# A change to a kernel

A Trainium2 kernel in Tile. Each change is traced through the code before it is run; then its result is given, and at the end why.

## The inputs

From the reference program:

~~~python
D_MODEL = 1024
BATCH = 1
SEQ = 512
DEPTH = 2
DEC_BATCH = 8
DEC_SEQ = 4
PAST_LEN = 2048
PAGE_SIZE = 128
HEAD_DIM = 64
N_MIXERS = 2
N_A_LAYERS = (DEPTH + 1) // 2
N_B_LAYERS = DEPTH // 2
WINDOWS = (128, 512, 2048)
DILATIONS = (1, 4, 16)
N_GROUPS = 3
GROUP_HEADS = 4
A_HEADS = N_GROUPS * GROUP_HEADS
A_KEYS = WINDOWS[0] // DILATIONS[0] + 1
A_QKV = 3 * A_HEADS * HEAD_DIM
A_OUT = GROUP_HEADS * HEAD_DIM
Q_BLOCK = 128
N_MEM = 256
MEM_HEADS = 4
MEM_W = MEM_HEADS * HEAD_DIM
RWKV_W = 3 * D_MODEL // 4
RWKV_HEADS = RWKV_W // HEAD_DIM
LORA_DECAY = 64
LORA_A = 64
C_SHIFT = 3 * RWKV_W + LORA_DECAY + LORA_A
GN_EPS = 64e-5
A_GATE = A_OUT + MEM_W
A_IN = A_QKV + MEM_W + A_GATE
B_GATE = RWKV_W + MEM_W
B_IN = C_SHIFT + MEM_W + B_GATE
N_BUCKETS = 32
MAX_DISTANCE = WINDOWS[-1]
RMS_EPS = 1e-6
NEG_INF = -1e30
SCALE = HEAD_DIM ** -0.5
kernel_name = "hybrid_dilated_rwkv7_memory_decoder_step"
~~~

The reference program's inputs, by name, type and shape:

~~~text
x_prompt: float32 [1, 512, 1024]
x_sample: float32 [8, 4, 1024]
mem_prompt: float32 [1, 256, 1024]
cache_mem_kv: float32 [2, 8, 256, 2, 4, 64]
cache_win0: float32 [1, 8, 128, 2, 4, 64]
cache_win1: float32 [1, 8, 512, 2, 4, 64]
cache_win2: float32 [1, 8, 2048, 2, 4, 64]
state_wkv: float32 [1, 8, 12, 64, 64]
state_shift: float32 [1, 8, 2432]
norm_pre: float32 [2, 1024]
norm_post: float32 [2, 1024]
norm_mem: float32 [2, 1024]
w_mem_kv: float32 [2, 1024, 512]
rel_bias: float32 [32, 12]
w_in_a: float32 [1, 1024, 3072]
w_out_a: float32 [1, 512, 1024]
w_in_b: float32 [1, 1024, 3712]
w_out_b: float32 [1, 1024, 1024]
rwkv_mu: float32 [1, 2432]
rwkv_w0: float32 [1, 768]
rwkv_w_up: float32 [1, 64, 768]
rwkv_a0: float32 [1, 768]
rwkv_a_up: float32 [1, 64, 768]
rwkv_k_k: float32 [1, 768]
rwkv_k_a: float32 [1, 768]
rwkv_r_k: float32 [1, 12, 64]
rwkv_ln_w: float32 [1, 768]
rwkv_ln_b: float32 [1, 768]
~~~

## The kernel

This version passes the check below. Parts that the changes do not touch are left out, as marked.

~~~python
import math
from contextlib import ExitStack
import numpy as np
import concourse.bass as bass
import concourse.bacc as bacc
import concourse.tile as tile
from concourse import mybir
import concourse.bass_utils as bass_utils
F32 = mybir.dt.float32
F32R = mybir.dt.float32r
AF = mybir.ActivationFunctionType
ALU = mybir.AluOpType
AX = mybir.AxisListType
PSUM = bass.MemoryType.PSUM
DRAM = bass.MemoryType.DRAM
TMPB = 7
PD = 2
RADD = (0, 3, 6)
GORDER = (8, 9, 0, 1, 2, 3, 6, 7, 4, 5)
FILL = (1, 1, 0, 0)
HB = 2
KB = 4
CCB = 5
SAMP = (2, 5, 9)
YB = (((0, 8), (8, 16)),) * 2 + (((0, 8), (8, 12), (12, 16)),)
CR = ((0, 8), (8, 16), (16, 17))
QO = (0, 2, 1, 3)
NT = 544
HF = 272
HALF = (slice(0, HF), slice(HF, NT))
SCALE = 0.125
NEG = -1e30
N_BUCKETS, MAX_DISTANCE = 32, 2048
GORD = (1, 2, 0)
def _bucket(dist):
    dist = np.asarray(dist)
    exact = N_BUCKETS // 2
    d = np.maximum(dist, 1).astype(np.float32)
    large = exact + (np.log(d / np.float32(exact)) / np.float32(math.log(MAX_DISTANCE / exact))
                     * np.float32(N_BUCKETS - exact)).astype(np.int32)
    return np.where(dist < exact, dist, np.minimum(large, N_BUCKETS - 1))
def _constants():
    c = {}
    c["ident"] = np.eye(128, dtype=np.float32)
    c["flip"] = np.ascontiguousarray(np.eye(128, dtype=np.float32)[::-1])
    ohp = np.zeros((33, 9, 256), np.float32)
    for m in range(9):
        for x in range(255):
            n = 127 - x
            if m < 7:
                k, dil = 4 * n + (3 - m), 1
            elif m == 7:
                k, dil = n, 4
            else:
                k, dil = (n // 4 if n % 4 == 0 else -1), 16
            if 0 <= k <= 128:
                ohp[_bucket(dil * k), m, x] = 1.0
            else:
                ohp[32, m, x] = 1.0
    c["ohp"] = ohp.reshape(33, 9 * 256)
    ohs = np.zeros((32, 4, 1248), np.float32)
    bad = np.zeros((8, 4, 1248), np.float32)
    for t in range(4):
        for j, dil in enumerate((4, 16)):
            for r in range(512):
                if r % 4 == t:
                    ohs[_bucket(dil * (128 - r // 4)), t, j * 512 + r] = 1.0
                else:
# ... lines 69 to 105 left out
    same = np.tile(st // 4 == tt // 4, (1, 2))
    c["mk"] = np.tile(mk, (4, 1))
    c["mks"] = np.tile(mk * same, (4, 1))
    m = np.ones((128, NT), np.float32)
    m[:, 0:512:32] = 0.0
    m[:, 512::4] = 0.0
    c["scanm"] = m
    c["smask"] = np.tile((st // 4 == np.arange(8)[None, :]).astype(np.float32), (4, 1))
# ... lines 114 to 116 left out
    c["ind2"] = np.repeat(np.eye(2, dtype=np.float32), 64, 0)
    return c
_CONST = _constants()
PV = {}
_n = 0
for _name, _w in (("pre0", 8), ("pre1", 8), ("post0", 8), ("post1", 8), ("mem0", 8), ("mem1", 8),
                  ("mu", 19), ("w0", 6), ("a0", 6), ("kk", 6), ("ka", 6), ("rk", 6), ("lnw", 6), ("lnb", 6)):
    PV[_name] = slice(_n, _n + _w)
    _n += _w
NPV = _n
class Ctx:
    pass
def _device(tc, I, O):
    nc = tc.nc
    es = ExitStack()
    def pool(stack, name, bufs=1, space=None, side=None):
        kw = {} if space is None else {"space": space}
        if side is not None:
            kw["side"] = side
        return stack.enter_context(tc.tile_pool(name=name, bufs=bufs, reuse_waits="tile", **kw))
# ... lines 137 to 141 left out
    pdr = es.enter_context(tc.tile_pool(name="dr", bufs=1, space=DRAM))
    psum, otag, p1s = [None], ["o"], []
    def ps_mm(name):
        return psum[0].tile([128, 512], F32, tag="mm", bufs=2, name=name)
    def ps_t(name):
        return psum[0].tile([128, 512], F32, tag="t", bufs=2, name=name)
    def ps_q(name):
        return psum[0].tile([128, 512], F32, tag="q" if p1s else "t", bufs=1 if p1s else 2, name=name)
    def ps_o(name):
        return psum[0].tile([128, 512], F32, tag=otag[0], bufs=1, name=name)
    def ps_s(name):
        return psum[0].tile([128, 1024], F32, tag="s", bufs=1, name=name)
    def ps_c(tag, name, bufs=1):
        return psum[0].tile([128, 512], F32, tag=tag, bufs=bufs, name=name)
    p0 = ExitStack()
    psum[0] = pool(p0, "ps0", 1, PSUM)
    ident = pc.tile([128, 128], F32, name="ident")
    pv = pc.tile([128, NPV], F32, name="pv")
    ones = pc.tile([128, 128], F32, name="ones")
    hmask = pc.tile([128, 4], F32, name="hmask")
    sel = pc.tile([128, 16], F32, name="sel")
    mhalf = pc.tile([128, 1], F32, name="mhalf")
    nc.vector.memset(ones, 1.0)
    nc.vector.memset(mhalf, -0.5)
    def vec(name, j):
        s = PV[name]
        return pv[:, s.start + j:s.start + j + 1]
    def split_piece(src, name, hl=None, lo_eng=nc.gpsimd):
        raw = pw.tile([128, 512], F32, tag="raw", bufs=3, name=f"raw_{name}")
        nc.sync.dma_start(raw, src)
        if hl is None:
            hi = pw.tile([128, 512], F32R, tag="hi", bufs=HB, name=f"hi_{name}")
            lo = pw.tile([128, 512], F32R, tag="lo", bufs=HB, name=f"lo_{name}")
        else:
            hi, lo = hl
        nc.scalar.copy(hi, raw)
        lo_eng.tensor_tensor(lo, raw, hi.bitcast(F32), ALU.subtract)
        return hi, lo
    def split_w(src, name, hl=None):
        return [split_piece(src[:, i * 512:i * 512 + 512], f"{name}{i}", hl and hl(i)) for i in range(2)]
    def mm1(ps, hi, lo, xh, xl, n, first, last):
        nc.tensor.matmul(ps[:, :n], hi, xh, start=first, stop=False)
        nc.tensor.matmul(ps[:, :n], lo, xh, start=False, stop=False)
        nc.tensor.matmul(ps[:, :n], hi, xl, start=False, stop=last)
    def mm3(ps, w, k0, xh, xl, nk, n):
        for kt in range(nk):
            hi, lo = w[(k0 + kt) // 4]
            ws = slice((k0 + kt) % 4 * 128, (k0 + kt) % 4 * 128 + 128)
            mm1(ps, hi[:, ws], lo[:, ws], xh[:, kt, :n], xl[:, kt, :n], n, kt == 0, kt == nk - 1)
    def add_squares(acc, sq, n, first, last):
        for i in (0, 256, 128) if n > 256 else (0, 128):
            w = min(128, n - i)
            nc.tensor.matmul(acc[0:w, i // 128:i // 128 + 1], sq[:, i:i + w], ones[:, 0:1],
                             start=first and i == 0, stop=last and i == 128)
    def rstd_of(acc, n, bank, name, out=None):
        nb = (n + 127) // 128
        rv = pn.tile([128, 2, 3], F32, tag="rv", name=f"rv_{name}")
# ... lines 199 to 205 left out
        rvx = pn.tile([128, 3, 128], F32, tag="rvx", bufs=1, name=f"rvx_{name}")
# ... lines 207 to 211 left out
        if out is None:
            return ps[:, :n]
        nc.scalar.copy(out, ps[:, :n])
    rs = {1: [px.tile([128, HF], F32, name=f"rs1{h}") for h in range(2)]}
    def xg_tiles(name):
        t = pxg.tile([128, 4, 8, HF], F32R, tag="xg", name=name)
        return [(t[:, 2 * h], t[:, 2 * h + 1]) for h in range(2)]
    kT, vM = {}, {}
    rsm = px.tile([128, 256], F32, name="rsm")
    def memory_in(l, pm, hl=None):
        if hl is None:
            hl = pm.tile([128, 2, 8, 256], F32R, name=f"mhl{l}")
        mh, ml = hl[:, 0], hl[:, 1]
        sq = []
        for i in range(2):
            m = pm.tile([128, 4, 256], F32, tag="mraw", bufs=2 - l, name=f"mraw{l}{i}")
            nc.sync.dma_start(m, I["mem"][:, 4 * i:4 * i + 4])
            for k in range(4):
                kt = 4 * i + k
                nc.scalar.activation(mh[:, kt], m[:, k], AF.Copy, scale=vec(f"mem{l}", kt))
                nc.vector.scalar_tensor_tensor(ml[:, kt], m[:, k], vec(f"mem{l}", kt), mh[:, kt].bitcast(F32),
                                               ALU.mult, ALU.subtract)
            if l == 0:
                nc.scalar.activation(m, m, AF.Square)
                sq.append(m)
        if l == 0:
            nc.vector.tensor_tensor(sq[0], sq[0], sq[1], ALU.add)
            acc = ps_q("ssm")
            for k in range(4):
                add_squares(acc, sq[0][:, k], 256, k == 0, k == 3)
            rstd_of(acc, 256, ps_q, "m", rsm)
        return mh, ml
    def memory_kv(l, mh, ml, pm, kvpool):
        kT[l] = kvpool.tile([128, 2, 256], F32, name=f"mkT{l}")
        vM[l] = kvpool.tile([128, 2, 256], F32, name=f"mvM{l}")
        for mt in range(4):
# ... lines 248 to 252 left out
            else:
                dst = pm.tile([128, 256], F32, tag="mvT", bufs=2, name=f"mvT{l}{mt}")
# ... lines 255 to 265 left out
    rs[0] = [pk0.tile([128, HF], F32, name=f"rs0{h}") for h in range(2)]
    SB = pk0.tile([128, 1152], F32, name="SB")
    SN = pk0.tile([128, 2, 96], F32, name="SN")
    pl = pool(p0, "l0", 1)
    qbd = pl.tile([128, 3, 2, 8, 32], F32, name="qbd")
    kn = pl.tile([128, 3, 2, 32], F32, name="kn")
    vn = pl.tile([32, 3, 256], F32, name="vn")
    o = pl.tile([128, 4, NT], F32, name="o0")
    pq = pool(pqs, "qkv", 1)
    vt = [pq.tile([128, 4, 256], F32, name=f"vt{g}") for g in range(3)]
    xg = xg_tiles("xg0")
    def proj(wsrc, name, evac, w=None):
        w = w or split_w(wsrc, name)
        ps = [ps_mm(f"{name}h{h}") for h in range(2)]
        for i, (hi, lo) in enumerate(w):
            for h in range(2):
                for k in range(4):
                    ws, kt = slice(k * 128, k * 128 + 128), 4 * i + k
                    mm1(ps[h], hi[:, ws], lo[:, ws], xg[h][0][:, kt, :], xg[h][1][:, kt, :], HF, kt == 0, kt == 7)
                if i:
                    evac(h, ps[h])
    nc.sync.dma_start(pv, I["pv"])
    first, sums = [], []
    with ExitStack() as pro:
        pm = pool(pro, "x", 1)
        for h in range(2):
            x = [pm.tile([128, 4, HF], F32, name=f"x{h}{i}") for i in range(2)]
            sq = []
            for i in range(2):
                nc.sync.dma_start(x[i], I["x"][h][:, 4 * i:4 * i + 4])
                if h == 0:
                    first.append(split_piece(I["w_in_a"][18][:, i * 512:i * 512 + 512], f"a18{i}", lo_eng=nc.vector))
                for k in range(4):
                    kt = 4 * i + k
                    nc.scalar.activation(xg[h][0][:, kt], x[i][:, k], AF.Copy, scale=vec("pre0", kt))
                    nc.vector.scalar_tensor_tensor(xg[h][1][:, kt], x[i][:, k], vec("pre0", kt),
                                                   xg[h][0][:, kt].bitcast(F32), ALU.mult, ALU.subtract)
                sq.append(pm.tile([128, 4, HF], F32, tag="sq", bufs=2, name=f"sq{h}{i}"))
                if i:
                    nc.scalar.activation(sq[i], x[i], AF.Square)
                else:
                    nc.gpsimd.tensor_tensor(sq[i], x[i], x[i], ALU.mult)
            sums.append(sq[0])
            nc.vector.tensor_tensor(sq[0], sq[0], sq[1], ALU.add)
            nc.vector.tensor_tensor(sq[0][:, 0:2], sq[0][:, 0:2], sq[0][:, 2:4], ALU.add)
            if h == 0:
                nc.sync.dma_start(ident, I["ident"])
        for j in range(2):
            def evac(h, ps, j=j):
                nc.vector.tensor_copy(o[:, 2 + j, HALF[h]], ps[:, :HF])
# ... lines 316 to 326 left out
    def qkv_column(kind, g, f):
        t = pq.tile([128, 4, 136], F32, tag="qkv"[kind], bufs=(6, KB, 2)[kind], name=f"t{kind}{g}{f}")
        def evac(h, ps):
            nc.vector.tensor_tensor(
                t[:, :, h * 68:h * 68 + 68].rearrange("p c i -> p i c"),
                ps[:, :HF].rearrange("p (i c) -> p i c", c=4),
                rs[0][h].rearrange("p (i c) -> p i c", c=4), ALU.mult)
# ... lines 334 to 336 left out
        if kind == 0:
            for hh in range(2):
                r = slice(64 * hh, 64 * hh + 64)
                s = (2 * f + hh) * 4
                nc.gpsimd.tensor_copy(qbd[r, g, f, :, s:s + 4], t[r, :, 128:136].rearrange("p t b -> p b t"))
            return
        nc.sync.dma_start(O["win"][kind - 1, g, f], t)
        if kind == 1:
            nc.gpsimd.tensor_copy(kn[:, g, f, :].rearrange("p (t b) -> p t b", b=8), t[:, :, 128:136])
            return
        pt = ps_t(f"vt{g}{f}")
        for c in range(4):
            nc.tensor.transpose(pt[:, c * 128:c * 128 + 128], t[:, c, 0:128], ident)
        nc.scalar.copy(vt[g][:, :, f * 128:f * 128 + 128], pt.rearrange("p (c d) -> p c d", c=4))
        vs = pq.tile([128, 4, 8], F32, tag="vs", bufs=2, name=f"vs{g}{f}")
# ... lines 352 to 355 left out
    QD = [slice(32 * b4, 32 * b4 + 32) for b4 in range(4)]
    def cross(l, qm, o, o0, pcache, pool):
        for f in range(2):
            for qb in range(4):
                n = f"x{l}{f}{qb}"
                if l:
                    S = [ps_t(f"S{n}{hh}") for hh in range(2)]
                else:
                    S = ps_s(f"S{n}")
                    S = [S[:, 0:512], S[:, 512:1024]]
# ... lines 366 to 369 left out
                P = pool.tile([128, 2, 256], F32, tag="xP", name=f"P{n}")
                m1 = pool.tile([128, 8], F32, tag="xm", name=f"m{n}")
# ... lines 372 to 374 left out
                for hh in range(2):
                    nc.scalar.activation(P[:, hh], S[hh][:, 0:256], AF.Exp, bias=m1[:, 2 + hh:3 + hh], scale=SCALE,
                                         accum_out=m1[:, 4 + hh:5 + hh])
                nc.vector.reciprocal(m1[:, 6:8], m1[:, 4:6])
                for hh in range(2):
                    nc.vector.tensor_scalar(P[:, hh], P[:, hh], m1[:, 6 + hh:7 + hh], None, ALU.mult)
                pt = ps_mm(f"pt{n}") if l else ps_c("so", f"pt{n}")
                for j in range(4):
                    nc.tensor.transpose(pt[:, j * 128:j * 128 + 128], P[:, j // 2, (j % 2) * 128:(j % 2) * 128 + 128], ident)
                PT = pool.tile([128, 4, 128], F32, tag="xPT", name=f"PT{n}")
# ... lines 385 to 392 left out
        xq = pool.tile([128, 2, 8, 32], F32, tag="xq", bufs=1, name=f"xq{l}")
# ... lines 394 to 399 left out
        for bg in range(2):
            n = f"y{l}{bg}"
            S = (ps_t if l else ps_s)(f"S{n}")
            kx = []
            for i in range(2):
                t = pcache.tile([128, 1024], F32, tag="cc", bufs=2 if l else CCB, name=f"kx{n}{i}")
# ... lines 406 to 412 left out
            P = pool.tile([128, 2, 256], F32, tag="xP", name=f"P{n}")[:, 0]
            m1 = pool.tile([128, 4], F32, tag="ym", name=f"m{n}")
            nc.vector.tensor_reduce(m1[:, 0:1], S[:, 0:256], AX.X, ALU.max)
            nc.vector.tensor_scalar(m1[:, 1:2], m1[:, 0:1], -SCALE, None, ALU.mult)
            nc.scalar.activation(P, S[:, 0:256], AF.Exp, bias=m1[:, 1:2], scale=SCALE, accum_out=m1[:, 2:3])
            nc.vector.reciprocal(m1[:, 3:4], m1[:, 2:3])
            nc.vector.tensor_scalar(P, P, m1[:, 3:4], None, ALU.mult)
            pt = ps_t(f"pt{n}") if l else ps_c("so", f"pt{n}")
            for j in range(2):
                nc.tensor.transpose(pt[:, j * 128:j * 128 + 128], P[:, j * 128:j * 128 + 128], ident)
            PT = pool.tile([128, 4, 128], F32, tag="xPT", name=f"PT{n}")[:, 0:2]
# ... lines 424 to 426 left out
            for i in range(2):
                t = pcache.tile([128, 1024], F32, tag="cc", bufs=2 if l else CCB, name=f"vx{n}{i}")
# ... lines 429 to 435 left out
            om = pool.tile([128, 4, 64], F32, tag="yom", name=f"om{n}")
            nc.vector.tensor_tensor(om, po[:, 0:256].rearrange("p (h d) -> p h d", h=4),
                                    hmask[:, :, None].to_broadcast([128, 4, 64]), ALU.mult)
            pt = ps_t(f"sel{n}") if l else ps_c("so", f"sel{n}")
            for f in range(2):
                nc.tensor.matmul(pt[:, f * 16:f * 16 + 16], om[:, 2 * f:2 * f + 2, :].rearrange("p h d -> p (h d)"), sel,
# ... lines 442 to 448 left out
    def cc(name):
        return pcache.tile([128, 1024], F32, tag="cc", bufs=CCB, name=name)
# ... lines 451 to 457 left out
    PB = pb_pool.tile([128, 4, 9 * 128], F32, tag="PB", bufs=1, name="PB")
    with ExitStack() as pro:
        pm = pool(pro, "bias", 1)
        ohp = pm.tile([33, 9 * 256], F32, name="ohp")
        rel = pm.tile([33, 12], F32, name="rel")
# ... lines 463 to 465 left out
        bv = pm.tile([4, 9 * 256], F32, name="bv")
# ... lines 467 to 470 left out
        bd = pdr.tile([4, 9 * 256], F32, name="bd")
        nc.sync.dma_start(bd, bv)
        flip = pm.tile([128, 128], F32, name="flip")
        nc.sync.dma_start(flip, I["flip"])
        for h in range(4):
            s = bd[h:h + 1, :]
            rb = pm.tile([128, 9 * 128], F32, tag="rb", bufs=2, name=f"rb{h}")
# ... lines 478 to 483 left out
        ohs = pm.tile([128, 1248], F32, name="ohs")
        bad = pm.tile([32, 1248], F32, name="bad")
        negsel = pm.tile([32, 256], F32, name="negsel")
        rel4 = pm.tile([128, 12], F32, name="rel4")
        dt4 = pm.tile([128, 4], F32, name="dt4")
        lg = pm.tile([128, 3, 4, 8, 4], F32, name="lg")
# ... lines 490 to 509 left out
    def attention(f, pat):
        q, k = [qkv[0, g, f] for g in range(3)], [qkv[1, g, f] for g in range(3)]
        for c in range(4):
            po = ps_o(f"o{f}{c}")
            for hh in range(2):
# ... lines 515 to 517 left out
                S = ps_s(f"S{n}")
# ... lines 519 to 521 left out
                P = pat.tile([128, 768], F32, tag="P", bufs=2, name=f"P{n}")
                m1 = pat.tile([128, 4], F32, tag="m", bufs=2, name=f"m{n}")
# ... lines 524 to 527 left out
                nc.vector.tensor_reduce(m1[:, 0:1], P, AX.X, ALU.max, negate=True)
                nc.scalar.activation(P, P, AF.Exp, bias=m1[:, 0:1], scale=1.0, accum_out=m1[:, 1:2])
                nc.vector.reciprocal(m1[:, 2:3], m1[:, 1:2])
                nc.vector.tensor_scalar(P, P, m1[:, 2:3], None, ALU.mult)
                PT = pat.tile([128, 6, 128], F32, tag="PT", bufs=2, name=f"PT{n}")
# ... lines 533 to 547 left out
    sP = [pst.tile([128, 1248], F32, name=f"sP{bg}") for bg in range(2)]
    def sample_keys(bg):
        for j in range(2):
            kc = [cc(f"kc{bg}{j}{b4}").rearrange("p (f r) -> p f r", f=2) for b4 in range(4)]
            for b4 in range(4):
                nc.sync.dma_start(kc[b4], I["kc"][4 * bg + b4, j])
            pt = ps_c("so", f"sA{bg}{j}")
            for f in range(2):
                for b4 in range(4):
# ... lines 557 to 561 left out
        nc.sync.dma_start(kc0, I["kc0"][4 * bg:4 * bg + 4].rearrange("b p f r -> p b f r"))
        pt = ps_c("so", f"sA{bg}2")
        for f in range(2):
            for b4 in range(4):
# ... lines 566 to 568 left out
    def sample_softmax(bg):
        P = sP[bg]
        pt = ps_c("so", f"sC{bg}")
        for j, g in enumerate(GORD):
            for f in range(2):
# ... lines 574 to 577 left out
        m1 = pst.tile([128, 4], F32, tag="m", bufs=2, name=f"sm{bg}")
        nc.vector.tensor_reduce(m1[:, 0:1], P, AX.X, ALU.max, negate=True)
        nc.scalar.activation(P, P, AF.Exp, bias=m1[:, 0:1], scale=1.0, accum_out=m1[:, 1:2])
        nc.vector.reciprocal(m1[:, 2:3], m1[:, 1:2])
        nc.vector.tensor_scalar(P, P, m1[:, 2:3], None, ALU.mult)
    PN = [pst.tile([32, 3, 128], F32, name=f"sPN{bg}") for bg in range(2)]
    def sample_turn(bg):
        P = sP[bg]
        PT = P[:, 0:1152].rearrange("p (j q) -> p j q", q=128)
        for a, b in ((0, 4), (4, 8), (8, 9)):
            pt = ps_c("so", f"spt{bg}{a}")
            for j in range(a, b):
                nc.tensor.transpose(pt[:, (j - a) * 128:(j - a) * 128 + 128], P[:, j * 128:j * 128 + 128], ident)
            nc.scalar.copy(PT[:, a:b], pt[:, :(b - a) * 128].rearrange("p (j q) -> p j q", q=128))
        pt = ps_c("so", f"spn{bg}")
        for j in range(3):
            nc.tensor.transpose(pt[0:32, j * 128:j * 128 + 128], P[:, 1152 + 32 * j:1184 + 32 * j], ident)
        nc.vector.tensor_copy(PN[bg], pt[0:32, 0:384].rearrange("p (j q) -> p j q", q=128))
    def sample_values(bg):
        PT = sP[bg][:, 0:1152].rearrange("p (j q) -> p j q", q=128)
        po = ps_c("so", f"so{bg}")
        for j in range(2):
            vc = [cc(f"vc{bg}{j}{b4}").rearrange("p (r c) -> p r c", r=4) for b4 in range(4)]
# ... lines 601 to 614 left out
        om = pst.tile([128, 4, 64], F32, tag="om", bufs=1, name=f"om{bg}")
        nc.vector.tensor_tensor(om, po[:, 0:256].rearrange("p (h d) -> p h d", h=4),
                                hmask[:, :, None].to_broadcast([128, 4, 64]), ALU.mult)
        pt = ps_c("so", f"osel{bg}")
        for f in range(2):
            nc.tensor.matmul(pt[:, f * 16:f * 16 + 16], om[:, 2 * f:2 * f + 2, :].rearrange("p h d -> p (h d)"), sel,
# ... lines 621 to 641 left out
    h0 = po_.tile([128, 4, 4, HF], F32R, name="h0")
    psc.close()
    x1d = pdr.tile([2, 128, 8, HF], F32, name="x1d")
    po_ = pool(pos, "out0", 1)
    u = pb_pool.tile([128, 4, NT], F32, tag="PB", bufs=1, name="u0")
    for j in (2, 3, 0, 1):
        def evac(h, ps, j=j):
            s = u[:, j, HALF[h]]
            gt = pn.tile([128, HF], F32, tag="gt", name=f"gt{j}{h}")
            nc.vector.scalar_tensor_tensor(s, ps[:, :HF], 0.5, rs[0][h], ALU.mult, ALU.mult)
            nc.scalar.activation(gt, s, AF.Tanh)
            nc.vector.scalar_tensor_tensor(s, gt, 1.0, s, ALU.add, ALU.mult)
            nc.vector.tensor_tensor(s, s, o[:, j, HALF[h]], ALU.mult)
            nc.scalar.copy(h0[:, 2 * h, j], s)
            nc.gpsimd.tensor_tensor(h0[:, 2 * h + 1, j], s, h0[:, 2 * h, j].bitcast(F32), ALU.subtract)
        proj(I["w_in_a"][20 + j], f"a{20 + j}", evac)
    z = [po_.tile([128, 8, HF], F32, name=f"z0{h}") for h in range(2)]
    def squares(acc, src, mt, name):
        sq = po_.tile([128, HF], F32, tag="sqo", bufs=4, name=f"sqo{name}")
        nc.scalar.activation(sq, src, AF.Square)
        return lambda: add_squares(acc, sq, HF, mt == 0, mt == 7)
    def bank(h):
        return ps_c("so", "ssz1") if h else ps_o("ssz0")
    acc, rp, wo = [bank(0), bank(1)], [None, None], []
    def product(h, mt):
        if h == 0:
            wo.append(split_piece(I["w_out_a"][mt // 2][:, mt % 2 * 512:mt % 2 * 512 + 512], f"o0{mt}",
                                  [po_.tile([128, 512], F32R, name=f"wo{i}{mt}") for i in range(2)]))
        hi, lo = wo[mt]
        ps = ps_mm(f"o0{mt}{h}")
        for k in (2, 3, 0, 1):
            ws = slice(k * 128, k * 128 + 128)
            mm1(ps, hi[:, ws], lo[:, ws], h0[:, 2 * h, k], h0[:, 2 * h + 1, k], HF, k == 2, k == 1)
        late = squares(acc[h], ps[:, :HF], mt, f"a{mt}{h}")
        nc.vector.tensor_scalar(z[h][:, mt], ps[:, :HF], vec("post0", mt), None, ALU.mult)
        return late
    def post(h, kt):
        xr = po_.tile([128, HF], F32, tag="xr", bufs=3, name=f"xr0{h}{kt}")
        nc.sync.dma_start(xr, I["x"][h][:, kt])
        nc.vector.tensor_tensor(z[h][:, kt], z[h][:, kt], rp[h], ALU.mult)
        (nc.vector if kt % 8 in RADD else nc.gpsimd).tensor_tensor(z[h][:, kt], z[h][:, kt], xr, ALU.add)
        nc.scalar.activation(xg[h][0][:, kt], z[h][:, kt], AF.Copy, scale=vec("pre1", kt))
        nc.vector.scalar_tensor_tensor(xg[h][1][:, kt], z[h][:, kt], vec("pre1", kt),
                                       xg[h][0][:, kt].bitcast(F32), ALU.mult, ALU.subtract)
        if kt == 0:
            acc[h] = bank(h)
        squares(acc[h], z[h][:, kt], kt, f"b{kt}{h}")()
        if kt == 7:
            nc.sync.dma_start(x1d[h], z[h])
    late = None
    for mt in range(8):
        f = product(0, mt)
        if late:
            late()
        late = f
    late()
    rp[0] = rstd_of(acc[0], HF, ps_q, "p00")
    mem1 = memory_in(1, po_, pb_pool.tile([128, 2, 8, 256], F32R, tag="PB", bufs=1, name="mem1"))
    xg = xg_tiles("xg1")
    late = None
    for mt in range(8):
        f = product(1, mt)
        if late:
            late()
        late = f
        if mt >= PD:
            post(0, mt - PD)
    late()
    for kt in range(8 - PD, 8):
        post(0, kt)
    rp[1] = rstd_of(acc[1], HF, ps_q, "p01")
    memory_kv(1, *mem1, po_, pc)
    for kt in range(8):
        post(1, kt)
    late = [lambda h=h, acc=acc[h]: rstd_of(acc, HF, ps_q, f"x1{h}", rs[1][h]) for h in range(2)]
    pos.close()
    pbs.close()
    p0.close()
    p1 = ExitStack()
    otag[0] = "y"
    p1s.append(1)
    psum[0] = pool(p1, "ps1", 1, PSUM)
    rw = pool(p1, "rw", 1)
    mk = rw.tile([128, 64], F32, name="mk")
    mks = rw.tile([128, 64], F32, name="mks")
    smask = rw.tile([128, 8], F32, name="smask")
    bd1 = rw.tile([128, 128], F32, name="bd1")
    ind2 = rw.tile([128, 2], F32, name="ind2")
    hv = rw.tile([128, 4, 6], F32, name="hv")
    shout = rw.tile([128, 19, 9], F32, name="shout")
    for t, n in ((mk, "mk"), (mks, "mks"), (smask, "smask"), (bd1, "bd1"), (ind2, "ind2")):
        nc.sync.dma_start(t, I[n])
    nc.vector.tensor_scalar(hv[:, 0], pv[:, PV["w0"]], 0.5, None, ALU.mult)
    nc.vector.tensor_scalar(hv[:, 1], pv[:, PV["a0"]], 0.5, None, ALU.mult)
    nc.vector.tensor_scalar(hv[:, 2], pv[:, PV["ka"]], 0.5, None, ALU.mult)
    nc.vector.tensor_scalar(hv[:, 3], pv[:, PV["ka"]], -0.5, 1.0, ALU.mult, ALU.add)
    CD = -0.5 * math.exp(-0.5)
    bvs = []
    pr = ExitStack()
    pp = pool(pr, "prep", 1)
    sh0 = pp.tile([128, 19, 8], F32, name="sh0")
    scanm = pp.tile([128, NT], F32, name="scanm")
    lora = pp.tile([128, NT], F32, name="lora")
    for t, n in ((sh0, "sh0"), (scanm, "scanm")):
        nc.sync.dma_start(t, I[n])
    def tmp(name):
        return pp.tile([128, 553], F32, tag="tmp", bufs=TMPB, name=name)
    def ch(t):
        return t.rearrange("p (c s) -> p c s", s=32)
    def column(m, out):
        C = pp.tile([128, 553], F32, tag="C", bufs=2, name=f"C{m}")
        S = C[:, 513:553].rearrange("p (b t) -> p b t", t=5)
        nc.gpsimd.memset(C[:, 0:1], 0.0)
        nc.gpsimd.tensor_copy(S[:, :, 0], sh0[:, m])
        def evac(h, ps):
            if late:
                late.pop(0)()
            if h == 0:
                nc.vector.tensor_tensor(C[:, 1:273], ps[:, :HF], rs[1][0], ALU.mult)
            else:
                nc.vector.tensor_tensor(C[:, 273:513], ps[:, :240], rs[1][1][:, 0:240], ALU.mult)
                nc.vector.tensor_tensor(S[:, :, 1:5], ps[:, 240:272].rearrange("p (b t) -> p b t", t=4),
                                        rs[1][1][:, 240:272].rearrange("p (b t) -> p b t", t=4), ALU.mult)
        proj(I["w_in_b"][m], f"b{m}", evac)
        nc.gpsimd.tensor_copy(shout[:, m, 0:1], C[:, 512:513])
        nc.gpsimd.tensor_copy(shout[:, m, 1:9], S[:, :, 4])
        d = tmp(f"d{m}")
        nc.gpsimd.tensor_tensor(d[:, 0:552], C[:, 0:552], C[:, 1:553], ALU.subtract)
        nc.vector.scalar_tensor_tensor(out[:, 0:512], d[:, 0:512], vec("mu", m), C[:, 1:513], ALU.mult, ALU.add)
        nc.vector.scalar_tensor_tensor(out[:, 512:544].rearrange("p (b t) -> p b t", t=4),
                                       d[:, 513:553].rearrange("p (b t) -> p b t", t=5)[:, :, 0:4], vec("mu", m),
                                       S[:, :, 1:5], ALU.mult, ALU.add)
    ud = pdr.tile([10, 128, NT], F32, name="ud")
    def gate(j):
        uj = rw.tile([128, NT], F32, tag="u", bufs=2, name=f"u1{j}")
        def evac(h, ps):
            s = uj[:, HALF[h]]
            if j >= 8:
                nc.vector.tensor_tensor(s, ps[:, :HF], rs[1][h], ALU.mult)
                return
            gt = pn.tile([128, HF], F32, tag="gt", name=f"gt1{j}{h}")
            nc.vector.scalar_tensor_tensor(s, ps[:, :HF], 0.5, rs[1][h], ALU.mult, ALU.mult)
            nc.scalar.activation(gt, s, AF.Tanh)
            nc.vector.scalar_tensor_tensor(s, gt, 1.0, s, ALU.add, ALU.mult)
        proj(I["w_in_b"][21 + j if j < 8 else 11 + j], f"b1{j}_", evac)
        nc.sync.dma_start(ud[j], uj)
    left = list(GORDER)
    def fill(n):
        for _ in range(n):
            if left:
                gate(left.pop(0))
    column(18, lora)
    fill(FILL[-1])
    nc.scalar.activation(lora[0:64], lora[0:64], AF.Tanh)
    def prep(g, st):
        AR = rw.tile([128, 2, 17, 64], F32, tag="AR", bufs=2, name=f"AR{g}")
        BK = rw.tile([128, 2, 17, 64], F32, tag="BK", bufs=2, name=f"BK{g}")
        SA = rw.tile([128, 2, 17, 32], F32, tag="SA", bufs=2, name=f"SA{g}")
        SR = rw.tile([128, 2, 17, 32], F32, tag="SR", bufs=2, name=f"SR{g}")
        UV = rw.tile([128, 17, 2, 64], F32, tag="UV", bufs=2, name=f"UV{g}")
        DT = rw.tile([128, 2, 24], F32, tag="DT", bufs=2, name=f"DT{g}")
        for j in range(2):
            p = 2 * g + j
            n = f"{p}"
            A_, R_ = AR[:, j, :, 0:32], AR[:, j, :, 32:64]
            B_, K_ = BK[:, j, :, 0:32], BK[:, j, :, 32:64]
            tw, ta = tmp(f"tw{n}")[:, :NT], tmp(f"ta{n}")[:, :NT]
            wl = pp.tile([128, 128], F32, tag="wl", bufs=2, name=f"wl{n}")
            nc.sync.dma_start(wl, I["wl"][p])
            for k, (dst, hb) in enumerate(((tw, 0), (ta, 1))):
                r = slice(64 * k, 64 * k + 64)
                for h in range(2):
                    ps = ps_t(f"lo{n}{k}{h}")
                    nc.tensor.matmul(ps[:, :HF], wl[r, :], lora[r, HALF[h]], start=True, stop=True)
                    nc.scalar.activation(dst[:, HALF[h]], ps[:, :HF], AF.Tanh, bias=hv[:, hb, p:p + 1], scale=0.5)
            L, Lx = tmp(f"L{n}")[:, :NT], tmp(f"Lx{n}")[:, :NT]
            nc.vector.tensor_scalar(tw, tw, CD, CD, ALU.mult, ALU.add)
            nc.vector.tensor_tensor_scan(L, scanm, tw, 0.0, ALU.mult, ALU.add)
            nc.gpsimd.tensor_tensor(Lx, L, tw, ALU.subtract)
            nc.scalar.activation(R_, ch(L), AF.Exp)
            nc.scalar.activation(A_, ch(Lx), AF.Exp)
            nc.scalar.activation(B_, ch(L), AF.Exp, scale=-1.0)
            a_, v_ = UV[:, :, j, 0:32], UV[:, :, j, 32:64]
            nc.gpsimd.tensor_copy(DT[:, j, 0:16], R_[:, 0:16, 31])
            nc.gpsimd.tensor_copy(DT[:, j, 16:24], R_[:, 16, 3:32:4])
            xk = tmp(f"xk{n}")[:, :NT]
            column(6 + p, xk)
            fill(FILL[g])
            kk, sq, kf = tmp(f"kk{n}")[:, :NT], tmp(f"sq{n}")[:, :NT], tmp(f"kf{n}")[:, :NT]
            nc.scalar.activation(kk, xk, AF.Copy, scale=vec("kk", p))
            nc.scalar.activation(sq, xk, AF.Square, scale=vec("kk", p))
            pss = ps_t(f"kn{n}")
            for t in range(5):
                w = 128 if t < 4 else 32
                nc.tensor.matmul(pss[0:w, 2 * t:2 * t + 2], sq[:, t * 128:t * 128 + w], ind2, start=True, stop=True)
            rv = pp.tile([128, 2, 10], F32, tag="rv", bufs=2, name=f"rv{n}")
            nc.vector.memset(rv[:, 0, 8:10], 1.0)
            nc.vector.tensor_scalar(rv[:, 0, 0:8], pss[:, 0:8], 1e-24, None, ALU.max)
            nc.vector.tensor_scalar(rv[0:32, 0, 8:10], pss[0:32, 8:10], 1e-24, None, ALU.max)
            nc.gpsimd.tensor_tensor(rv[:, 1], rv[:, 0], mhalf.to_broadcast([128, 10]), ALU.pow)
            rvx = pp.tile([128, 10, 64], F32, tag="rvx", bufs=1, name=f"rvx{n}")
            nc.scalar.copy(rvx, rv[:, 1, :, None].to_broadcast([128, 10, 64]))
            rvx = rvx.rearrange("p t f -> p (t f)")
            pb1, pb2 = ps_t(f"kb{n}"), ps_t(f"kc{n}")
            for t in range(5):
                w = 128 if t < 4 else 32
                dst = pb1[:, t * 128:t * 128 + 128] if t < 4 else pb2[:, 0:32]
                nc.tensor.matmul(dst, rvx[0:w, t * 128:t * 128 + 128], ident[0:w, 0:w],
                                 start=True, stop=True)
            nc.vector.tensor_scalar(kf, ta, hv[:, 2, p:p + 1], hv[:, 3, p:p + 1], ALU.mult, ALU.add)
            nc.gpsimd.tensor_tensor(kf, xk, kf, ALU.mult)
            nc.vector.tensor_tensor(kk[:, 0:512], kk[:, 0:512], pb1, ALU.mult)
            nc.vector.tensor_tensor(kk[:, 512:544], kk[:, 512:544], pb2[:, 0:32], ALU.mult)
            nc.vector.scalar_tensor_tensor(ta, ta, 1.0, kk, ALU.add, ALU.mult)
            nc.vector.tensor_tensor(K_, ch(kf), B_, ALU.mult)
            nc.vector.scalar_tensor_tensor(B_, ch(ta), 0.5, B_, ALU.mult, ALU.mult)
            nc.vector.scalar_tensor_tensor(A_, ch(kk), -1.0, A_, ALU.mult, ALU.mult)
            nc.gpsimd.tensor_copy(a_, A_)
            xr = tmp(f"xr{n}")[:, :NT]
            column(p, xr)
            fill(FILL[g])
            nc.vector.tensor_tensor(R_, ch(xr), R_, ALU.mult)
            nc.vector.scalar_tensor_tensor(xr, xr, vec("rk", p), kf, ALU.mult, ALU.mult)
            xv = tmp(f"xv{n}")[:, :NT]
            column(12 + p, xv)
            fill(FILL[g])
            bv = rw.tile([128, NT], F32, tag="bv", bufs=6, name=f"bv{n}")
            bvs.append(bv)
            for h in range(2):
                ps = ps_t(f"bo{n}{h}")
                nc.tensor.matmul(ps[:, :HF], bd1, xr[:, HALF[h]], start=True, stop=True)
                nc.vector.tensor_tensor(bv[:, HALF[h]], ps[:, :HF], xv[:, HALF[h]], ALU.mult)
            nc.gpsimd.tensor_scalar(bv, bv, vec("lnb", p), None, ALU.add)
            nc.gpsimd.tensor_copy(v_, ch(xv))
            for c0, c1 in CR:
                w = c1 - c0
                pt = ps_t(f"av{n}{c0}")
                for c in range(c0, c1):
                    for hh in range(2):
                        r = slice(64 * hh, 64 * hh + 64)
                        nc.tensor.matmul(pt[r, (c - c0) * 64:(c - c0) * 64 + 64], UV[r, c, j, :], ident[r, r],
                                         start=True, stop=True)
                nc.scalar.copy(UV[:, c0:c1, j, :], pt[:, 0:w * 64].rearrange("p (c v) -> p c v", v=64))
            for c0, c1 in CR:
                w = c1 - c0
                m = mk if c0 < 16 else mks
                pt = ps_t(f"sc{n}{c0}")
                for c in range(c0, c1):
                    for hh in range(2):
                        r = slice(64 * hh, 64 * hh + 64)
                        nc.tensor.matmul(pt[r, (c - c0) * 64:(c - c0) * 64 + 64], BK[r, j, c, :], AR[r, j, c, :],
                                         start=True, stop=True)
                pt = pt[:, 0:w * 64].rearrange("p (c v) -> p c v", v=64)
                for dst, k in ((SA, 0), (SR, 1)):
                    nc.vector.tensor_tensor(dst[:, j, c0:c1], pt[:, :, 32 * k:32 * k + 32],
                                            m[:, None, 32 * k:32 * k + 32].to_broadcast([128, w, 32]), ALU.mult)
            nc.vector.tensor_tensor(BK[:, j, 0:16], BK[:, j, 0:16], DT[:, j, 0:16, None].to_broadcast([128, 16, 64]), ALU.mult)
            bs = BK[:, j, 16].rearrange("p (k b t) -> p k b t", k=2, t=4)
            nc.gpsimd.tensor_tensor(bs, bs, DT[:, j, None, 16:24, None].to_broadcast([128, 2, 8, 4]), ALU.mult)
            for c0, c1 in CR:
                w = c1 - c0
                pt = ps_t(f"bk{n}{c0}")
                for c in range(c0, c1):
                    for hh in range(2):
                        r = slice(64 * hh, 64 * hh + 64)
                        nc.tensor.matmul(pt[r, (c - c0) * 64:(c - c0) * 64 + 64], BK[r, j, c, :], ident[r, r],
                                         start=True, stop=True)
                nc.scalar.copy(BK[:, j, c0:c1, :], pt[:, 0:w * 64].rearrange("p (c v) -> p c v", v=64))
        st.AR, st.BK, st.SA, st.SR, st.UV, st.DT = AR, BK, SA, SR, UV, DT
    def recur(g, st):
        AR, BK, SA, SR, UV, DT = st.AR, st.BK, st.SA, st.SR, st.UV, st.DT
        d1 = pdr.tile([2, 32, 34, 32], F32, tag="d1", bufs=2, name=f"d1{g}")
        d2 = pdr.tile([2, 34, 32, 32], F32, tag="d2", bufs=2, name=f"d2{g}")
        TT = rw.tile([68, 32, 32], F32, tag="TT", bufs=1, name=f"TT{g}")
# ... lines 916 to 920 left out
        for s in range(1, 31):
            w = 31 - s
            pd = rw.tile([68, 256], F32, tag="pd", bufs=1, name=f"pd{g}{s}")
# ... lines 924 to 953 left out
        def norm(yps, n, c0):
            st = rw.tile([128, 4, 8], F32, tag="gst", bufs=2, name=f"gst{g}{c0}")
            y = rw.tile([128, 8, 64], F32, tag="yc", bufs=1, name=f"yc{g}{c0}")[:, 0:n]
            y2 = rw.tile([128, 8, 64], F32, tag="zx", bufs=2, name=f"y2{g}{c0}")[:, 0:n]
# ... lines 958 to 972 left out
            for j in range(2):
                p = 2 * g + j
                o_ = ch(bvs[p])[:, c0:c0 + n]
                nc.vector.scalar_tensor_tensor(o_, pt[:, :, j], vec("lnw", p), o_, ALU.mult, ALU.add)
        zrs = {}
        def sample(j):
            p = 2 * g + j
            n = f"s{p}"
            S0 = rw.tile([128, 8, 64], F32, tag="S0", bufs=1, name=f"S0{n}")
# ... lines 982 to 986 left out
            zt = rw.tile([128, 8, 64], F32, tag="zx", bufs=2, name=f"zt{n}")
            nc.vector.tensor_tensor(zt, pz.rearrange("p (b v) -> p b v", b=8),
                                    smask[:, :, None].to_broadcast([128, 8, 64]), ALU.mult)
            zr = rw.tile([128, 64], F32, tag="zr", bufs=2, name=f"zr{n}")
# ... lines 991 to 1000 left out
            UX = rw.tile([128, 8, 64], F32, tag="zx", bufs=2, name=f"UX{n}")
# ... lines 1002 to 1009 left out
        def sample_y():
            yps = ps_q(f"ys{g}")
            for k in range(2):
                for q in QO:
                    hh, j = q // 2, q % 2
                    r, r1, rq = (slice(64 * hh, 64 * hh + 64), slice(64 * hh + 32, 64 * hh + 64), slice(32 * q, 32 * q + 32))
                    if k == 0:
                        nc.tensor.matmul(yps[rq, 0:64], SR[r, j, 16, :], UV[r, 16, j, :], start=True, stop=False)
                    else:
                        nc.tensor.matmul(yps[rq, 0:64], ident[r1, r1], zrs[j][r1], start=False, stop=True)
            norm(yps, 1, 16)
        St = rw.tile([128, 2, 64], F32, tag="St", bufs=4, name=f"St{g}i")
# ... lines 1022 to 1040 left out
        for c in range(16):
# ... lines 1042 to 1056 left out
            Sd = rw.tile([128, 2, 64], F32, tag="Sd", bufs=2, name=f"Sd{n}")
# ... lines 1058 to 1062 left out
            Sn = rw.tile([128, 2, 64], F32, tag="St", bufs=4, name=f"St{n}")
# ... lines 1064 to 1085 left out
    qm1 = pxx.tile([128, 2, NT], F32, name="qm1")
    om1 = pxx.tile([128, 2, NT], F32, name="om1")
# ... lines 1088 to 1090 left out
    def gated(j, hs=(0, 1)):
        if 0 in hs:
            us[j] = rw.tile([128, NT], F32, tag="u", bufs=2, name=f"ug{j}")
            nc.sync.dma_start(us[j], ud[j])
        for h in hs:
            uj = us[j][:, HALF[h]]
            nc.vector.tensor_tensor(uj, uj, (bvs[j] if j < 6 else om1[:, j - 6])[:, HALF[h]], ALU.mult)
            nc.scalar.copy(h1[h][0][:, j], uj)
            nc.gpsimd.tensor_tensor(h1[h][1][:, j], uj, h1[h][0][:, j].bitcast(F32), ALU.subtract)
    us = {}
    for j in (0, 1, 2, 3, 6, 7):
        gated(j)
    z = [rw.tile([128, 8, HF], F32, tag=t, bufs=2, name=f"z1{t}") for t in ("AR", "BK")]
    w2h = rw.tile([128, 4, 512], F32R, tag="UV", bufs=2, name="w2h")
    w2l = [rw.tile([128, 2, 512], F32R, tag=t, bufs=2, name=f"w2l{t}") for t in ("SA", "SR")]
# ... lines 1106 to 1118 left out
    xrs = [rw.tile([128, 8, HF], F32, tag=t, bufs=2, name=f"xr1{t}") for t in ("AR", "BK")]
    for h in range(2):
# ... lines 1121 to 1125 left out
        for mt in range(8):
# ... lines 1127 to 1132 left out
            sq = pxx.tile([128, HF], F32, tag="sqo", bufs=3, name=f"sqo1{mt}{h}")
            nc.scalar.activation(sq, z[h][:, mt], AF.Square)
            late.append((sq, mt))
            if mt:
                sq, m = late.pop(0)
                add_squares(acc, sq, HF, m == 0, False)
        add_squares(acc, late[0][0], HF, False, True)
        rp = rstd_of(acc, HF, ps_t, f"p1{h}")
        for kt in range(8):
            nc.vector.scalar_tensor_tensor(z[h][:, kt], z[h][:, kt], vec("post1", kt), rp, ALU.mult, ALU.mult)
            (nc.vector if kt in RADD else nc.gpsimd).tensor_tensor(z[h][:, kt], z[h][:, kt], xrs[h][:, kt], ALU.add)
            if kt % 2:
# ... lines 1145 to 1148 left out
_OUT = {
# ... lines 1150 to 1156 left out
def _feat(v):
    return v.reshape(-1, 128).T
def _wtiles(w):
    K, M = w.shape
    return w.reshape(K // 128, 128, M // 128, 128).transpose(2, 1, 0, 3).reshape(M // 128, 128, K)
def kernel(**inputs):
    a = {k: np.asarray(v) for k, v in inputs.items()}
    I = dict(_CONST)
    xs = np.concatenate([a["x_prompt"][0], a["x_sample"].reshape(32, 1024)], 0)
    I["x"] = xs.reshape(2, HF, 8, 128).transpose(0, 3, 2, 1)
    I["mem"] = a["mem_prompt"][0].reshape(256, 8, 128).transpose(2, 1, 0)
    I["pv"] = np.concatenate([_feat(v) for v in (
        a["norm_pre"][0], a["norm_pre"][1], a["norm_post"][0], a["norm_post"][1], a["norm_mem"][0], a["norm_mem"][1],
        a["rwkv_mu"][0], a["rwkv_w0"][0], a["rwkv_a0"][0], a["rwkv_k_k"][0], a["rwkv_k_a"][0],
# ... lines 1171 to 1196 left out
    for n, v in I.items():
        v = np.ascontiguousarray(v)
        arrays[f"in_{n}"] = v
        ia[n] = nc.dram_tensor(f"in_{n}", v.shape, mybir.dt.from_np(v.dtype), kind="ExternalInput").ap()
    for n, s in _OUT.items():
        oa[n] = nc.dram_tensor(f"out_{n}", s, F32, kind="ExternalOutput").ap()
# ... lines 1203 to 1205 left out
    G = {n: np.asarray(r[f"out_{n}"]) for n in _OUT}
    global DBG
    DBG = G
# ... lines 1209 to 1211 left out
    ws = win[..., 128:136].transpose(1, 4, 3, 0, 2).reshape(3, 1, 8, 4, 2, 4, 64)
    y = G["y"].transpose(0, 3, 2, 1).reshape(NT, 1024)
    kp = G["wkv_p"].reshape(3, 2, 64, 2, 64).transpose(0, 3, 1, 4, 2).reshape(1, 1, 12, 64, 64)
    ks = G["wkv_s"].reshape(6, 2, 64, 8, 64).transpose(3, 0, 1, 4, 2).reshape(1, 8, 12, 64, 64)
    sh = G["shift"].transpose(2, 1, 0).reshape(9, 2432)
    out = (y[None, :512], y[512:].reshape(8, 4, 1024), mk, wp[0, None, None, 384:], wp[1, None, None], wp[2, None, None],
           ws[0], ws[1], ws[2], kp, ks, sh[None, 0:1], sh[None, 1:9])
    return tuple(np.ascontiguousarray(v) for v in out)
~~~

## The check

Each version is built for the chip and then run in the instruction-level simulator with its race detector on. The run must end, and the outputs must be finite and agree with the reference within bounds. A version can fail by a data race, a semaphore race, a deadlock, NaN or inf, wrong values, a read of memory that it has not written, or a refusal by the build. The simulator fills memory that was never written with NaN and refuses most reads of bytes that still belong to an earlier tile. Tile gives a tile its slot at its first write; tiles of one tag take their slots in the order in which the code first writes them, while other ready work may be reordered; a deadlock over slots is found when the kernel is built.

## Change 1, to the kernel above

~~~diff
--- before.py
+++ after.py
@@ -13,7 +13,7 @@
 AX = mybir.AxisListType
 PSUM = bass.MemoryType.PSUM
 DRAM = bass.MemoryType.DRAM
-TMPB = 7
+TMPB = 20
 PD = 2
 RADD = (0, 3, 6)
 GORDER = (8, 9, 0, 1, 2, 3, 6, 7, 4, 5)
~~~

### Trace

1. The diff has one hunk: `TMPB = 7` becomes `TMPB = 20`. The only printed reader is `tmp(name)`, `pp.tile([128, 553], F32, tag="tmp", bufs=TMPB, ...)`, so SBUF tag `tmp` in pool `prep` goes from 7 to 20 slots. PSUM tags, shapes and indices are unchanged.

2. Could more slots break ordering? Per `j`, `prep` writes `tw, ta, L, Lx, xk, d(6+p), kk, sq, kf, xr, d(p), xv, d(12+p)`, which is 13 tiles, after `d18` from `column(18, lora)`. With 7 slots the eighth first write (`sq`) waits for the release of `d18`. With 20 slots the first pair takes slots 1 to 14, and the second pair's seventh tile is the first to reuse a slot. A longer ring only removes waits between release and first write; each tile's own read-after-write edges are still made by Tile. No wait cycle arises from extra slots.

3. Is anything read unwritten in the fresh slots? `d` is written over `[:, 0:552]` and read at `0:512` and at `513:553` with `[:, :, 0:4]`, whose last column is 551. The others are used as `[:, :NT]` and written whole: `tw`/`ta` by both `HALF` slices, `xk`/`xr`/`xv` by `out[:, 0:512]` and `out[:, 512:544]`. This closes: nothing depends on old contents.

4. Growth: 553 × 4 = 2212 bytes per partition per slot; 13 more give 28,756 bytes. Tag `tmp` goes from 15,484 to 44,240. That is large, so the pools live beside `prep` need a sum.

5. Pool `prep`, after the change: `sh0` 19·8·4 = 608, `scanm` 2176, `lora` 2176, `tmp` 44,240, `C` 2·2212 = 4424, `wl` 2·512 = 1024, `rv` 2·80 = 160, `rvx` 2560. Total 57,368, against 28,612 before.

6. Pool `rw`, tags visible and used by `prep`, `recur` or `gate`:
 - `mk`, `mks`, `smask`, `bd1`, `ind2`, `hv`, `shout`: 256+256+32+512+8+96+684 = 1844.
 - `u` 2·2176 = 4352; `AR` and `BK` 2·8704 each = 34,816; `SA` and `SR` 2·4352 each = 17,408; `UV` 17,408; `DT` 384; `bv` 6·2176 = 13,056.
 - `TT` 4096, `pd` 1024, `gst` 256, `yc` 2048, `zx` 4096, `S0` 2048, `zr` 512, `St` 2048, `Sd` 1024.
 Sum: 106,420. Further `rw` tiles may sit in the left-out lines of `recur`, `norm` and `sample`; they are not guessed.

7. Tiles outside `p1` still held in this phase:
 - `pw`: `raw` 3·2048, `hi` and `lo` 2·2048 each: 14,336. `proj` still calls `split_w`.
 - `xg1`: 4·8·272·4 = 34,816, read by every `proj` of layer 1.
 - `rs1` 2·1088 and `rsm` 1024, both from `px`: 3200.
 - Constants: `ident` 512, `pv` 109·4 = 436, `ones` 512, `hmask` 16, `sel` 64, `mhalf` 4: 1544; layer 1's `mkT1` and `mvM1`, put in `pc` by `memory_kv(1, *mem1, po_, pc)`: 4096.
 - `pn`: `rvx` 1536, `gt` 1088, `rv` 24, at one buffer: 2648.
 Sum: 60,640.

8. Before: 28,612 + 106,420 + 60,640 = 195,672 bytes. After: 224,428 bytes, as a lower bound. The Trainium skill's SBUF page gives 224 KiB active per partition, of which about 208 KiB = 212,992 remain after the 16 KiB descriptor scratch. The old sum leaves about 17,320 bytes; the growth is 28,756. The new sum exceeds the limit by about 11,400 bytes, outside the 5 KiB margin.

9. Could the pools avoid coexisting? `prep` fills AR, BK, SA, SR, UV, DT and `bv` of `rw` while its `tmp` tiles live, and calls `column` and `gate`, which use `pw`, `xg` and `rs[1]`. `rw` was opened before `pp` in the same phase, so its whole extent is reserved. `pos.close()`, `pbs.close()` and `p0.close()` already freed layer 0 and are not counted.

10. Could the scratch be absent? The construction of `nc` is left out. Against 229,376 bytes the visible sum would leave only 4948 bytes for padding, unprinted `rw` tiles and any still-open pool. The refusal then rests on the reserve or on those tiles, so a small doubt remains.

11. Finding: ordering and coverage are sound, with step 3's `d` reads closed by its `0:552` write. The first fault is space: `prep` with 20 `tmp` slots does not fit beside `rw`, `xg1` and `pw`. The forecast is that the build refuses the kernel when allocating SBUF.

Verdict before the run: the build refuses it (chance of passing: 9 in 100).

### Result

The version was refused by the build.

~~~text
ValueError: Not enough space for pool "prep" with 56.65625 kb per partition, max_allocated=0 in MemoryType.SB. There was 43.5 kb per partition left
  Pool allocated at kernel.py:136
  line 1204, in kernel: _device(tc, ia, oa)
  line 1148, in _device: es.close()
~~~

## Trying a fix

Steps 8 and 11 of the trace found this: pool `prep` needs 56.65625 kb, 58,016 bytes, against 43.5 kb, 44,544 bytes. The excess is 13,472 bytes. A padded `tmp` slot is 2240 bytes, so six fewer slots still miss by 32 bytes; seven fewer fit.

~~~diff
--- before.py
+++ after.py
@@ -14,5 +14,5 @@
 PSUM = bass.MemoryType.PSUM
 DRAM = bass.MemoryType.DRAM
-TMPB = 20
+TMPB = 13
 PD = 2
 RADD = (0, 3, 6)
~~~

With 13 slots `prep` takes 58,016 - 7 * 2240 = 42,336 bytes and leaves 2208 of the 44,544. The ring stays deeper than 7 and holds the 13 `tmp` tiles of one `j`, so reuse comes later and no new wait cycle arises. The remaining risk is a pool in left-out lines that opens beside `prep`, or a fault hidden by the reordering that later reuse permits. Both look small. Chance of passing: 91 in 100.

The patched version passed the check.

The run confirms that `prep` fits with 13 `tmp` slots and that no later pool or ordering fault was hidden; the patched version was not run on a chip. The patch cures the fault for the check by making the pool smaller. It gives up 7 of the 13 slots that the change added and keeps 6. That 14 slots would miss by 32 bytes is arithmetic which no run tested. Steps 8 and 11 found only that the pool does not fit; the sizes that the try gives with them come from the build's message.

## Why change 1 failed

The deciding rule comes from the build's message: a pool must fit in what the other pools leave, and all `bufs` slots of a tag are reserved, however few are live at once. A slot is the tile rounded up to 32 bytes, which makes the pool's total come out exactly. Before the change, `TMPB = 7` kept `prep` at 28,896 bytes, with 15,648 to spare.

On a chip. The build refuses this version, so no program exists and nothing reaches a chip.

The trace in hindsight. The forecast was right; step 8 decided it by setting the growth against the room left.

Step 2 is false at "the eighth first write (`sq`) waits for the release of `d18`": after `d18` come `tw`, `ta`, `L`, `Lx`, `d`, `xk`, so the eighth is `kk`.

Step 4's "28,756 bytes" leaves out padding; 29,120 are allocated. Step 5's "Total 57,368, against 28,612 before" is 58,016 against 28,896 for the same reason. Step 8's "about 17,320 bytes" and "about 11,400 bytes" follow from its sums of visible, unpadded tiles; by the message the room was 15,648 bytes and the excess is 13,472. The "5 KiB margin" that it names has no source in the code or in the earlier steps.

Step 7 guessed `pn` "at one buffer", its pool line being left out, and step 6 could not count any `rw` tiles in left-out lines. Step 10's doubt about fit is settled; the message does not name the scratch.

To carry over. When a change raises `bufs` on an SBUF tag, multiply the added slots by the padded bytes per partition of the tag's largest tile. Compare that with the space that remains once all concurrently open pools, this pool at its old size included, are taken off: here 29,120 bytes against 15,648.
